# A change to a kernel

A Trainium2 kernel in Tile for eight cores. Each change is traced through the code before it is run; then its result is given, and at the end why.

## The inputs

From the reference program:

~~~python
D_MODEL = 1024
BATCH = 1
SEQ = 1024
DEPTH = 1
MIX_WIDTH = D_MODEL
SGU_GROUPS = 4
SGU_CH = D_MODEL // 8
SGU_WIDTH = SGU_GROUPS * SGU_CH
CHUNK = 128
DIFF_HEADS = 4
DIFF_QK_DIM = D_MODEL // 16
DIFF_V_DIM = 2 * DIFF_QK_DIM
DIFF_QK_WIDTH = DIFF_HEADS * 2 * DIFF_QK_DIM
DIFF_WIDTH = DIFF_HEADS * DIFF_V_DIM
Q_BLOCK = 128
IN_WIDTH = 2 * SGU_WIDTH + 2 * DIFF_QK_WIDTH + DIFF_WIDTH
MEM_LEN = 256
MEM_HEADS = 4
MEM_HEAD_DIM = D_MODEL // MEM_HEADS
MEM_WIDTH = MEM_HEADS * MEM_HEAD_DIM
N_GROUPS = 4
EXPERTS_PER_GROUP = 8
N_EXPERTS = N_GROUPS * EXPERTS_PER_GROUP
TOP_K = 2
D_EXPERT = D_MODEL // 2
EXPERT_BLOCK = 128
RMS_EPS = 1e-6
LN_EPS = 1e-5
kernel_name = "hymba_sgu_diffattn_alibi_memxattn_hmoe"
~~~

The reference program's inputs, by name, type and shape, before any split over the cores:

~~~text
x: bfloat16 [1, 1024, 1024]
mem: bfloat16 [1, 256, 1024]
norm_mix: bfloat16 [1, 1024]
w_in: bfloat16 [1, 1024, 2560]
sgu_ln_g: bfloat16 [1, 4, 128]
sgu_ln_b: bfloat16 [1, 4, 128]
sgu_w: bfloat16 [1, 4, 128, 128]
sgu_b: bfloat16 [1, 4, 128]
lambda_q1: bfloat16 [1, 64]
lambda_k1: bfloat16 [1, 64]
lambda_q2: bfloat16 [1, 64]
lambda_k2: bfloat16 [1, 64]
diff_subln: bfloat16 [1, 128]
w_out: bfloat16 [1, 1024, 1024]
norm_xq: bfloat16 [1, 1024]
norm_mem: bfloat16 [1, 1024]
w_q_mem: bfloat16 [1, 1024, 1024]
w_kv_mem: bfloat16 [1, 1024, 2048]
w_o_mem: bfloat16 [1, 1024, 1024]
norm_ffn: bfloat16 [1, 1024]
w_router_group: bfloat16 [1, 1024, 4]
b_router_group: bfloat16 [1, 4]
w_router_expert: bfloat16 [1, 1024, 32]
b_router_expert: bfloat16 [1, 32]
w_gate: bfloat16 [1, 32, 1024, 512]
w_up: bfloat16 [1, 32, 1024, 512]
w_down: bfloat16 [1, 32, 512, 1024]
norm_final: bfloat16 [1024]
~~~

## The kernel

This version passes the check below. Parts that the changes do not touch are left out, as marked.

~~~python
import numpy as np
import concourse.bass as bass
import concourse.tile as tile
from concourse import mybir
from contextlib import ExitStack
from concourse.replica_groups import get_cc_xor_peer_info
F32 = mybir.dt.float32
BF = mybir.dt.bfloat16
F16 = mybir.dt.float16
I32 = mybir.dt.int32
ACT = mybir.ActivationFunctionType
ALU = mybir.AluOpType
AX = mybir.AxisListType
ENG = mybir.EngineType
G8 = [list(range(8))]
C = 24
C0 = 16
C1 = C - C0
A2A = "R p S f -> S p R f"
# ... lines 20 to 23 left out
    with tc.manual_schedule(engines={ENG.PE, ENG.Activation, ENG.DVE, ENG.Pool, ENG.SP}):
        body(tc, ins, outs)
def body(tc, ins, outs):
    nc = tc.nc
    pid_sp = nc.sync.partition_id()
    pid_pl = nc.gpsimd.partition_id()
    with ExitStack() as es:
        cst = es.enter_context(tc.sbuf_pool(name="cst", bufs=1))
        wts = es.enter_context(tc.sbuf_pool(name="wts", bufs=1))
# ... lines 33 to 35 left out
        pA = esA.enter_context(tc.sbuf_pool(name="pA", bufs=1))
        def k4(shape, dt, name):
            return pA.tile(shape, dt, tag="k4", bufs=4, name=name)
        def ps(shape=(128, 512), dt=F32):
            return psp.tile(list(shape), dt, tag="ps", bufs=8, name="pst")
        def small(shape, dt=F32, name="sm"):
            return act.tile(list(shape), dt, name=name)
        def load(dst, src, after=None, **kw):
            d = nc.sync.dma_start(out=dst, in_=src, **kw)
            if after is not None:
                tc.add_manual_dep(d.ins, after.ins.name,
                                  mybir.DependencyInfo(mybir.DependencyClass.Sync, mybir.DependencyReason.DATA), reason="pace")
            return d
        dummy = cst.tile([128, 1], F32, name="dummy")
        def mark():
            return nc.gpsimd.memset(dummy[:], 0.0)
        def bigw(name):
            return wts.tile([128, 8, 1024], BF, tag="bigw", bufs=4, name=name)
        def w8(name, shape):
            return wts.tile(shape, BF, tag="w8", bufs=3, name=name)
# ... lines 56 to 59 left out
        w_in = ins["w_in"][0].rearrange("(k p) n -> p k n", p=128)
        w_qk = bigw("w_qk")
        gl = cst.tile([29, 128], BF, name="gl")
        sgw = wts.tile([128, 4, 128], BF, name="sgw")
        lng = pA.tile([128, 512], BF, name="lng")
        lnb = pA.tile([128, 512], BF, name="lnb")
# ... lines 66 to 78 left out
        w_uv = bigw("w_uv")
        mem = k4([128, 2, 1024], BF, "mem")
        load(mem[:], ins["mem"][0].rearrange("(m p) d -> p m d", p=128))
        w_kv = wts.tile([128, 8, 256], BF, name="w_kv")
# ... lines 83 to 91 stand in the diff
        idf = cst.tile([128, 128], F32, name="idf")
        nc.gpsimd.memset(idf[:], 1.0)
        nc.gpsimd.affine_select(out=idf[:], in_=idf[:], compare_op=ALU.is_equal, fill=0.0, base=0,
# ... lines 95 to 97 left out
        idb = cst.tile([128, 128], BF, name="idb")
        nc.vector.tensor_copy(idb[:], idf[:])
        idh = cst.tile([128, 128], F16, name="idh")
        nc.vector.tensor_copy(idh[:], idf[:])
        def powm(out, in_, eps):
# ... lines 103 to 109 stand in the diff
            for _ in range(n):
                nc.tensor.matmul(p[:, :w], wz[:, 0:128], wz[:, :w], start=True, stop=True)
        junk = act.tile([128, 1024], BF, name="junk")
        def sq(src, n, ms):
            nc.scalar.activation(junk[:, :src.shape[-1]], src, ACT.Square, scale=float(n) ** -0.5, accum_out=ms)
        def mm(out, pairs, start=True, stop=True, chk=False):
            n = len(pairs)
            for i, (l, r) in enumerate(pairs):
                nc.tensor.matmul(out, l, r, start=(start and i == 0), stop=(stop and i == n - 1), skip_group_check=chk)
        def split(hi, lo, src):
            nc.scalar.copy(hi, src)
            nc.vector.tensor_tensor(out=lo, in0=src, in1=hi, op=ALU.subtract)
# ... lines 122 to 130 stand in the diff
                    k = 4 * q + j
                    gsplit(out[0][:, k], out[1][:, k], pp[j % 2][:, 128 * (j // 2):128 * (j // 2) + 128], g[:, k:k + 1])
        def hilo(name):
# ... lines 134 to 141 stand in the diff
        warm(30)
        pg = ps((128, 1024), BF)
        nc.tensor.transpose(pg[:, 0:8], gmx[:], idb[0:8, 0:8])
        gTm = cst.tile([128, 8], F32, name="gTm")
        nc.vector.tensor_copy(gTm[:], pg[:, 0:8])
        ms = small([128, 1], name="msx")
        sq(x[:], 1024, ms[:])
        powm(ms[:], ms[:], 1e-6)
# ... lines 150 to 155 stand in the diff
        nc.vector.tensor_copy(bias[:], ioi[:])
        nc.vector.tensor_scalar(out=bias[:], in0=bias[:], scalar1=pc[:, 0:1], scalar2=None, op0=ALU.mult)
        nc.gpsimd.affine_select(out=bias[:, 896:1024], in_=bias[:, 896:1024], compare_op=ALU.is_ge, fill=-1e30,
                                base=0, pattern=[[-1, 128]], channel_multiplier=1)
        tri = cst.tile([128, 128], BF, name="tri")
# ... lines 161 to 168 stand in the diff
                for b, (p, off) in enumerate(((pq, 0), (pk, 512))):
                    for h in range(4):
                        nc.tensor.matmul(p[:, 128 * h:128 * h + 128], w_qk[:, k, off + 128 * h:off + 128 * h + 128], hT[t][:, k],
                                         start=(k == 0 and t == 0 and h == 0), stop=(k == 7 and t == 1 and h == 3),
                                         skip_group_check=True)
# ... lines 174 to 177 left out
        g_mem, g_xq, g_ffn = gT[:, 0:8], gT[:, 8:16], gT[:, 16:24]
        sgbT = gT[:, 25:29]
# ... lines 180 to 187 stand in the diff
                nc.scalar.activation(hi, src, ACT.Copy, scale=sc)
                nc.vector.scalar_tensor_tensor(out=lo, in0=src, scalar=sc, in1=hi, op0=ALU.mult, op1=ALU.subtract)
        Q = pA.tile([128, 8, 128], BF, name="Q")
# ... lines 191 to 194 left out
        with tc.collective(replica_groups=G8, shared_outs=[Q[:], K[:], KL[:], V[:], KV[:]], sems=3) as cc:
            s_qk, s_v, s_kv = cc.sems
            qh, ql, kh, kl = qk
# ... lines 198 to 206 stand in the diff
            pv = p[:].rearrange("p (h d) -> p h d", h=4)
            nc.scalar.copy(vd[:, 0::2, 0], pv)
            nc.vector.tensor_tensor(out=vd[:, 0::2, 1], in0=pv, in1=vd[:, 0::2, 0], op=ALU.subtract)
            nc.vector.tensor_copy(vd[:, 1::2], vd[:, 0::2])
            cc.remote_dma_broadcast_einops(V[:].rearrange("p r a d -> p r (a d)"), vd[:].rearrange("p r a d -> p r (a d)"),
# ... lines 212 to 230 stand in the diff
                p = ps()
                mm(p[:], [(hT[i][:, k], w_uv[:, k, 512 - 512 * n:1024 - 512 * n]) for k in range(8) for i in range(2)])
                nc.scalar.activation((gv[:].rearrange("p g c -> p (g c)"), uu[:])[n], p[:], ACT.Gelu)
            osend = [None]
            st = {}
            def S(i):
# ... lines 237 to 240 left out
                for c in range(nch):
# ... lines 242 to 244 left out
                    mm(p[:, :w], [(Q[:, i], K[:, kb]), (Q[0:64, i], KL[:, kb])])
                    nc.vector.tensor_tensor_reduce(out=sb[:, 512 * c:512 * c + w], in0=p[:, :w],
                                                   in1=bias[:, 1024 - nk + 512 * c:1024 - nk + 512 * c + w],
# ... lines 248 to 254 stand in the diff
            def T(i):
                pr, sm = st[i]
                nk = (i + 1) * 128
                pT = ps((128, 1024), F16)
                for b in range(i + 1):
                    nc.tensor.transpose(pT[:, 128 * b:128 * b + 128], pr[:, 128 * b:128 * b + 128], idh[:])
                pts = pA.tile([128, 1024], F16, tag="pts", bufs=2, name="pts")
# ... lines 262 to 268 stand in the diff
                if i == 7:
                    osend[0] = pA.tile([128, 8, 128], F32, tag="mo", bufs=2, name="osend")
                po = ps((128, 128))
                mm(po[:], [(pts[:, 128 * b:128 * b + 128], V[:, b, a]) for b in range(i + 1) for a in range(2)])
                nc.scalar.activation(osend[0][:, i], po[:], ACT.Copy, scale=co[:])
            def mem_norm(dgs):
                for q in range(2):
                    pp = ps(), ps()
# ... lines 277 to 301 left out
            def sgu_w():
                pw = ps((128, 1024), BF)
                for g in range(4):
                    nc.tensor.transpose(pw[:, 128 * g:128 * g + 128], sgw[:, g], idb[:])
                nc.scalar.copy(wsT[:].rearrange("p g t -> p (g t)"), pw[:, :512])
                nc.gpsimd.affine_select(out=wsT[:], in_=wsT[:], compare_op=ALU.is_ge, fill=0.0, base=0,
                                        pattern=[[0, 4], [1, 128]], channel_multiplier=-1)
            mv = small([128, 4, 2], name="mv")
            lr = small([128, 4], name="lr")
            def sgu_stats():
                st6 = small([128, 4, 6], name="st6")
                for g in range(4):
                    nc.vector.bn_stats(out=st6[:, g], in_=gv[:, g])
                    nc.vector.bn_aggr(out=mv[:, g], in_=st6[:, g])
                nc.gpsimd.tensor_copy(lr[:], mv[:, :, 1])
                powm(lr[:], lr[:], 1e-5)
            def sgu_ln():
                for g in range(4):
                    nc.vector.tensor_scalar(out=gv[:, g], in0=gv[:, g], scalar1=mv[:, g, 0:1], scalar2=lr[:, g:g + 1],
                                            op0=ALU.subtract, op1=ALU.mult)
                nc.gpsimd.tensor_tensor(out=vnf, in0=vnf, in1=lng[:], op=ALU.mult)
                nc.gpsimd.tensor_tensor(out=vnf, in0=vnf, in1=lnb[:], op=ALU.add)
            def sgu_mm():
# ... lines 325 to 329 left out
                for g in range(4):
                    sl = slice(128 * g, 128 * g + 128)
                    nc.vector.scalar_tensor_tensor(out=ao[:, sl], in0=p[:, sl], scalar=sgbT[:, g:g + 1], in1=uu[:, sl],
                                                   op0=ALU.add, op1=ALU.mult)
            cT = hilo("cT")
            def a_T():
                p = ps()
# ... lines 337 to 350 stand in the diff
            ld = small([128, 2], name="ld")
            nc.vector.tensor_reduce(out=ld[:], in_=lp[:], axis=AX.X, op=ALU.add)
            le = small([128, 2], name="le")
# ... lines 354 to 380 stand in the diff
        T(2)
        S(0)
        P(2)
        T(1)
# ... lines 385 to 438 stand in the diff
            for n in range(2):
# ... lines 440 to 447 stand in the diff
            return o, r
        xT = hilo("xT")
# ... lines 450 to 453 left out
        qT = hilo("qT")
        oT = (pA.tile([128, 8, 128], BF, tag="qk", bufs=4, name="oTh"), pA.tile([128, 8, 128], BF, tag="qk", bufs=4, name="oTl"))
# ... lines 456 to 468 stand in the diff
            for R in (2 * hd, 2 * hd + 1):
                prs += [(qT[0][:, R], KV[:, R, 0]), (qT[0][:, R], KV[:, R, 1]), (qT[1][:, R], KV[:, R, 0])]
# ... lines 471 to 484 left out
        def mD(hd):
            p = ps((128, 256))
            for j in range(2):
                R = 2 * hd + j
                mm(p[:, 128 * j:128 * j + 128],
                   [(KV[:, R, 2 + a, 128 * m:128 * m + 128], mpT[:, 2 * hd + m]) for m in range(2) for a in range(2)])
            sl = slice(2 * hd, 2 * hd + 2)
            split(oT[0][:, sl], oT[1][:, sl], p[:].rearrange("p (j t) -> p j t", j=2))
        def mE(hd):
            for n in range(2):
                sl = slice(512 * n, 512 * n + 512)
# ... lines 496 to 508 stand in the diff
        mB(3)
        mC(2)
# ... lines 511 to 517 left out
        mE(2)
        tT = hilo("tT")
# ... lines 520 to 532 stand in the diff
        nc.vector.tensor_scalar(out=gmask[:, :, 0], in0=lg[:, 0:4], scalar1=gm[:], scalar2=-1e30, op0=ALU.is_lt, op1=ALU.mult)
        el = small([128, 4, 8], name="el")
        nc.vector.tensor_tensor(out=el[:], in0=lg[:, 4:36].rearrange("p (g e) -> p g e", g=4),
                                in1=gmask[:].broadcast_to([128, 4, 8]), op=ALU.add)
        elf = el[:].rearrange("p g e -> p (g e)")
        m8 = small([128, 8], name="m8")
# ... lines 539 to 579 stand in the diff
        gsum = small([128, 1], name="gsum")
        nc.scalar.activation(gex[:], lg[:, 0:4], ACT.Exp, bias=gneg[:], accum_out=gsum[:])
        dl = small([128, 1], name="dl")
# ... lines 583 to 595 left out
        W = small([128, 32], name="W")
        nc.vector.tensor_scalar(out=W[:], in0=oh1[:], scalar1=w1[:], scalar2=None, op0=ALU.mult)
        nc.vector.scalar_tensor_tensor(out=W[:], in0=oh2[:], scalar=w2[:], in1=W[:], op0=ALU.mult, op1=ALU.add)
        Wv = W[:].rearrange("p (r e) -> p e r", e=4)
# ... lines 600 to 659 stand in the diff
                mm(pc_[n][:], [(cm0[:, e], y0r[:, e, sl])], start=(e == 0), stop=False)
            for n in range(2):
# ... lines 662 to 707 stand in the diff
~~~

## The check

Each version is built for the chip and then run in the instruction-level simulator with its race detector on. The run must end, and the outputs must be finite and agree with the reference within bounds. A version can fail by a data race, a semaphore race, a deadlock, NaN or inf, wrong values, a read of memory that it has not written, or a refusal by the build. The simulator fills memory that was never written with NaN and refuses most reads of bytes that still belong to an earlier tile. Tile gives a tile its slot at its first write; tiles of one tag take their slots in the order in which the code first writes them, while other ready work may be reordered; a deadlock over slots is found when the kernel is built. The race detector takes semaphore waits and drains, with what follows from them, as order. Queue order serves between TensorE's matmuls and transposes, except in the row-tile case below; on another engine it does not order a compute instruction's write after an earlier compute instruction's read, whatever the distance. It also counts as data races, when nothing orders them, two engines on one PSUM bank and 32-partition quadrant, reads included; two matmuls from different row tiles of one tiling mode into one bank and quadrant; and two Pool instructions in which different Q7 cores both read or both write the same 16 partitions, the cores being counted from each operand's start partition. A wait on an engine's compute instruction covers its earlier compute instructions. Most reads of SBUF or PSUM bytes last written under another tensor's name are refused, padding included.

## Change 1, to the kernel above

~~~diff
--- before.py
+++ after.py
@@ -83,9 +83,14 @@
         wkv_d = ins["w_kv_mem"][0].rearrange("(k p) n -> p k n", p=128)
         load(w_kv[:, :, 0:128], wkv_d[:, :, bass.ds(pid_sp * 128, 128)])
         load(w_kv[:, :, 128:256], wkv_d[:, :, bass.ds(pid_sp * 128 + 1024, 128)])
+        load(sgw[:], ins["sgu_w"][0].rearrange("g t s -> t g s"))
+        load(lng[:], ins["sgu_ln_g"][0].rearrange("g c -> (g c)").partition_broadcast(128))
+        load(lnb[:], ins["sgu_ln_b"][0].rearrange("g c -> (g c)").partition_broadcast(128))
+        load(w_uv[:, 0:4], w_in[:, 0:4, 0:1024])
+        load(w_uv[:, 4:8], w_in[:, 4:8, 0:1024])
         tab = np.zeros((8, 4), np.float32)
         for c in range(8):
-            tab[c] = [2.0 ** (-2.0 * (c // 2 + 1)), 1.0 - c % 2, float(c % 2), 0.0]
+            tab[c, 0] = 2.0 ** (-2.0 * (c // 2 + 1))
         tabd = nc.inline_tensor(tab, name="core_table")
         pc = cst.tile([128, 4], F32, name="pc")
         nc.gpsimd.dma_start(out=pc[:], in_=tabd[bass.ds(pid_pl, 1), :].rearrange("a b -> (a b)").partition_broadcast(128))
@@ -103,7 +108,7 @@
             n = out.free_size() if callable(out.free_size) else out.free_size
             nc.gpsimd.tensor_scalar(out=out, in0=in_, scalar1=eps, scalar2=None, op0=ALU.add)
             nc.gpsimd.tensor_tensor(out=out, in0=out, in1=mhalf[:, 0:n], op=ALU.pow)
-        wz = cst.tile([128, 512], BF, name="wz")
+        wz = cst.tile([128, 128], BF, name="wz")
         nc.gpsimd.memset(wz[:], 0.0)
         def warm(n, w=128):
             p = ps()
@@ -122,9 +127,11 @@
         def gsplit(hi, lo, src, g):
             nc.scalar.activation(hi, src, ACT.Copy, scale=g)
             nc.vector.scalar_tensor_tensor(out=lo, in0=src, scalar=g, in1=hi, op0=ALU.mult, op1=ALU.subtract)
-        def banked(out, make, g):
+        def banked(out, make, g, mid=None):
             for q in range(2):
                 pp = ps(), ps()
+                if q and mid:
+                    mid()
                 for j in range(4):
                     make(4 * q + j, pp[j % 2][:, 128 * (j // 2):128 * (j // 2) + 128])
                 for j in range(4):
@@ -134,8 +141,8 @@
             return (act.tile([128, 8, 128], BF, tag="hlh", bufs=2, name=name + "h"),
                     act.tile([128, 8, 128], BF, tag="hll", bufs=2, name=name + "l"))
         def diag(r, name):
-            dh = pA.tile([128, 128], BF, tag="dh", bufs=2, name=name + "h")
-            dl = pA.tile([128, 128], BF, tag="dl", bufs=2, name=name + "l")
+            dh = pA.tile([128, 128], BF, tag="dh", bufs=3, name=name + "h")
+            dl = pA.tile([128, 128], BF, tag="dl", bufs=3, name=name + "l")
             nc.vector.tensor_scalar(out=dh[:], in0=idf[:], scalar1=r, scalar2=None, op0=ALU.mult)
             nc.vector.scalar_tensor_tensor(out=dl[:], in0=idf[:], scalar=r, in1=dh[:], op0=ALU.mult, op1=ALU.subtract)
             return dh[:], dl[:]
@@ -150,6 +157,9 @@
         dg = diag(ms[:], "dgx")
         hT = hilo("hT")
         banked(hT, lambda k, p: mm(p, [(x[:, 128 * k:128 * k + 128], d) for d in dg]), gTm)
+        mm_ = small([128, 2], name="msm")
+        for m in range(2):
+            sq(mem[:, m], 1024, mm_[:, m:m + 1])
         ioi = k4([128, 1024], I32, "ioi")
         nc.gpsimd.iota(ioi[:], pattern=[[1, 1024]], base=-896, channel_multiplier=-1)
         bias = pA.tile([128, 1024], F32, name="bias")
@@ -161,8 +171,12 @@
         nc.gpsimd.memset(tri[:], 1.0)
         nc.gpsimd.affine_select(out=tri[:], in_=tri[:], compare_op=ALU.is_gt, fill=0.0, base=0,
                                 pattern=[[1, 128]], channel_multiplier=-1)
+        onesb = cst.tile([128, 128], BF, name="onesb")
+        nc.gpsimd.memset(onesb[:], 1.0)
         ioc_i = cst.tile([128, C], I32, name="ioc_i")
         nc.gpsimd.iota(ioc_i[:], pattern=[[1, C]], base=0, channel_multiplier=0)
+        powm(mm_[:], mm_[:], 1e-6)
+        dgm = [diag(mm_[:, m:m + 1], "dgm%d" % m) for m in range(2)]
         pq, pk = ps(), ps()
         for k in range(8):
             for t in range(2):
@@ -180,8 +194,8 @@
         gsub = cst.tile([128, 1], F32, name="gsub")
         nc.vector.tensor_scalar(out=gsub[:], in0=gT[:, 24:25], scalar1=0.8, scalar2=None, op0=ALU.mult)
         qk = [pA.tile([64, 8, 128], BF, tag="qk", bufs=4, name="qk%d" % i) for i in range(4)]
-        for b, p in ((0, pq), (2, pk)):
-            for s in range(2):
+        for s in range(2):
+            for b, p in ((0, pq), (2, pk)):
                 src = p[64 * s:64 * s + 64].rearrange("p (h t) -> p h t", h=4)
                 hi, lo = qk[b][:, s::2], qk[b + 1][:, s::2]
                 sc = 0.125 if b == 0 else 1.0
@@ -198,9 +212,6 @@
             for o, i in ((Q[0:64], qh), (K[0:64], kh), (K[64:128], kh), (Q[64:128], ql), (KL[:], kl)):
                 cc.remote_dma_broadcast_einops(o, i[:], remote_sem=s_qk, rearrange=A2A)
             cc.wait_inc(s_qk, 80, acquire=[Q[:], K[:], KL[:]])
-            m_qk = mark()
-            load(w_uv[:, 0:4], w_in[:, 0:4, 0:1024], after=m_qk)
-            load(w_uv[:, 4:8], w_in[:, 4:8, 0:1024])
             vd = pA.tile([128, 8, 2, 128], BF, tag="vo", name="vd")
             p = ps()
             mm(p[:], [(hT[i][:, k], w_v[:, k]) for k in range(8) for i in range(2)])
@@ -212,19 +223,12 @@
                                            remote_sem=s_v, rearrange=A2A)
             cc.wait_inc(s_v, 16, acquire=[V[:]])
             m_v = mark()
-            load(sgw[:], ins["sgu_w"][0].rearrange("g t s -> t g s"), after=m_v)
-            load(lng[:], ins["sgu_ln_g"][0].rearrange("g c -> (g c)").partition_broadcast(128))
-            load(lnb[:], ins["sgu_ln_b"][0].rearrange("g c -> (g c)").partition_broadcast(128))
             w_out = bigw("w_out")
             wo_d = ins["w_out"][0].rearrange("(k p) n -> p k n", p=128)
-            load(w_out[:, 0:4], wo_d[:, 0:4])
+            load(w_out[:, 0:4], wo_d[:, 0:4], after=m_v)
             load(w_out[:, 4:8], wo_d[:, 4:8])
-            mm_ = small([128, 2], name="msm")
             mnh = pA.tile([128, 8, 256], BF, tag="mo", bufs=2, name="mnh")
             mnl = pA.tile([128, 8, 256], BF, tag="mo", bufs=2, name="mnl")
-            for m in range(2):
-                sq(mem[:, m], 1024, mm_[:, m:m + 1])
-            powm(mm_[:], mm_[:], 1e-6)
             gv = pA.tile([128, 4, 128], F32, name="gv")
             uu = pA.tile([128, 512], F32, name="uu")
             def gate(n):
@@ -248,7 +252,7 @@
                                                    scale=1.0, scalar=-3e38, op0=ALU.add, op1=ALU.max, accum_out=mxs[:, c:c + 1])
                 nmx = small([128, 1], name="nmx%d" % i)
                 nc.vector.tensor_reduce(out=nmx[:], in_=mxs[:, :nch], axis=AX.X, op=ALU.max, negate=True)
-                pr = pA.tile([128, 1024], F16, tag="pr", bufs=3, name="pr")
+                pr = pA.tile([128, 1024], F16, tag="pr", bufs=2, name="pr")
                 sm = small([128, 1], name="smx%d" % i)
                 nc.scalar.activation(pr[:, :nk], sb[:, :nk], ACT.Exp, bias=nmx[:], accum_out=sm[:])
                 st[i] = [pr, sm]
@@ -262,7 +266,6 @@
                 nc.vector.tensor_copy(pts[:, :nk], pT[:, :nk])
                 co = small([128, 1], name="co%d" % i)
                 nc.vector.reciprocal(co[:], sm[:])
-                nc.vector.tensor_tensor(out=co[:], in0=co[:], in1=sgn[:], op=ALU.mult)
                 st[i] = [pts, co]
             def P(i):
                 pts, co = st[i]
@@ -337,14 +340,17 @@
                 for j in range(4):
                     nc.tensor.transpose(p[:, 128 * j:128 * j + 128], ao[:, 128 * j:128 * j + 128], idf[:])
                 split(cT[0][:, 0:4], cT[1][:, 0:4], p[:].rearrange("p (j t) -> p j t", j=4))
-            mem_norm([diag(mm_[:, m:m + 1], "dgm%d" % m) for m in range(2)])
+            mem_norm(dgm)
+            gate(0)
+            sgu_w()
             mem_k()
+            sgu_stats()
             mem_v()
             cc.remote_dma_broadcast_einops(KV[:].rearrange("p r a d -> p r (a d)"), kvs[:].rearrange("p a d -> p (a d)"),
                                            remote_sem=s_kv, repeat="R p f -> S p R f")
             cc.wait_inc(s_kv, 16, acquire=[KV[:]])
             m_kv = mark()
-            gate(0)
+            sgu_ln()
             gate(1)
             lp = small([128, 2, 64], name="lp")
             nc.vector.tensor_tensor(out=lp[:], in0=lamv[:, 0::2], in1=lamv[:, 1::2], op=ALU.mult)
@@ -354,27 +360,23 @@
             nc.scalar.activation(le[:], ld[:], ACT.Exp)
             lam = small([128, 1], name="lam")
             nc.vector.tensor_tensor(out=lam[:], in0=le[:, 0:1], in1=le[:, 1:2], op=ALU.subtract)
-            nc.vector.tensor_scalar(out=lam[:], in0=lam[:], scalar1=0.2, scalar2=pc[:, 2:3], op0=ALU.add, op1=ALU.mult)
-            sgn = small([128, 1], name="sgn")
-            nc.vector.tensor_tensor(out=sgn[:], in0=pc[:, 1:2], in1=lam[:], op=ALU.subtract)
+            nc.vector.tensor_scalar(out=lam[:], in0=lam[:], scalar1=0.2, scalar2=-1.0, op0=ALU.add, op1=ALU.mult)
             S(7)
+            sgu_mm()
             S(6)
-        sgu_w()
-        sgu_stats()
+        a_T()
         T(7)
         S(5)
         P(7)
         T(6)
         S(4)
         P(6)
-        sgu_ln()
         T(5)
         S(3)
         P(5)
         T(4)
         S(2)
         P(4)
-        sgu_mm()
         T(3)
         S(1)
         P(3)
@@ -385,54 +387,66 @@
         T(0)
         P(1)
         P(0)
-        a_T()
         w_q = bigw("w_q")
         wq_d = ins["w_q_mem"][0].rearrange("(k p) n -> p k n", p=128)
         load(w_q[:, 0:4], wq_d[:, 0:4], after=m_kv)
         load(w_q[:, 4:8], wq_d[:, 4:8])
+        w_o = bigw("w_o")
+        wom_d = ins["w_o_mem"][0].rearrange("(k p) n -> p k n", p=128)
+        load(w_o[:, 0:4], wom_d[:, 0:4])
+        load(w_o[:, 4:8], wom_d[:, 4:8])
         orecv = pA.tile([128, 8, 128], F32, tag="vo", name="orecv")
         with tc.collective(replica_groups=G8, shared_outs=[orecv[:]], sems=1) as cc:
             (recv,) = cc.sems
             cc.remote_dma_broadcast_einops(orecv[:], osend[0][:], remote_sem=recv, rearrange=A2A)
             cc.wait_inc(recv, 16, acquire=[orecv[:]])
             m_o = mark()
-        w_o = bigw("w_o")
-        wom_d = ins["w_o_mem"][0].rearrange("(k p) n -> p k n", p=128)
-        load(w_o[:, 0:4], wom_d[:, 0:4], after=m_o)
-        load(w_o[:, 4:8], wom_d[:, 4:8])
         brt = cst.tile([128, 36], BF, name="brt")
-        load(brt[:, 0:4], ins["b_router_group"][0].partition_broadcast(128))
+        load(brt[:, 0:4], ins["b_router_group"][0].partition_broadcast(128), after=m_o)
         load(brt[:, 4:36], ins["b_router_expert"][0].partition_broadcast(128))
         w_r = wts.tile([128, 8, 36], BF, name="w_r")
         load(w_r[:, :, 0:4], ins["w_router_group"][0].rearrange("(k p) n -> p k n", p=128))
         load(w_r[:, :, 4:36], ins["w_router_expert"][0].rearrange("(k p) n -> p k n", p=128))
+        gffr = cst.tile([128, 1024], BF, name="gffr")
+        load(gffr[:], ins["norm_ffn"][0].partition_broadcast(128))
         wg_d = ins["w_gate"][0].rearrange("e (k p) f -> e p k f", p=128)
         wu_d = ins["w_up"][0].rearrange("e (k p) f -> e p k f", p=128)
         wd_d = ins["w_down"][0].rearrange("e (k p) f -> e p k f", p=128)
         WE = {}
-        def load_expert(e, after=None):
-            wgu = bigw("wgu")
-            wd = w8("wd", [128, 4, 1024])
-            for t, d in ((wgu[:, :, 0:512], wg_d), (wgu[:, :, 512:1024], wu_d), (wd[:], wd_d)):
-                load(t, d[bass.ds(pid_sp * 4 + e, 1)].rearrange("o p k f -> p (o k) f"), after=after)
-            WE[e] = (wgu, wd)
+        def load_expert(e, parts="gud"):
+            if "g" in parts:
+                WE[e] = [bigw("wgu"), None]
+            if "d" in parts:
+                WE[e][1] = w8("wd", [128, 4, 1024])
+            for c, d in (("g", wg_d), ("u", wu_d), ("d", wd_d)):
+                if c in parts:
+                    t = {"g": WE[e][0][:, :, 0:512], "u": WE[e][0][:, :, 512:1024], "d": WE[e][1] and WE[e][1][:]}[c]
+                    load(t, d[bass.ds(pid_sp * 4 + e, 1)].rearrange("o p k f -> p (o k) f"))
         load_expert(0)
         px = ps(), ps()
         for n in range(2):
             sl = slice(512 * n, 512 * n + 512)
             mm(px[n][:], [(cT[i][:, k], w_out[:, k, sl]) for k in range(4) for i in range(2)], stop=False)
+        warm(32)
         oo = k4([128, 4, 128], F32, "oo")
-        nc.vector.tensor_tensor(out=oo[:], in0=orecv[:, 0::2], in1=orecv[:, 1::2], op=ALU.add)
         oms = small([128, 4], name="oms")
+        for h in range(2):
+            nc.vector.scalar_tensor_tensor(out=oo[:, 2 * h:2 * h + 2], in0=orecv[:, 4 * h + 1:4 * h + 4:2], scalar=lam[:],
+                                           in1=orecv[:, 4 * h:4 * h + 4:2], op0=ALU.mult, op1=ALU.add)
         for g in range(4):
             sq(oo[:, g], 128, oms[:, g:g + 1])
         powm(oms[:], oms[:], 1e-6)
         for g in range(4):
-            nc.vector.tensor_scalar(out=oo[:, g], in0=oo[:, g], scalar1=oms[:, g:g + 1], scalar2=None, op0=ALU.mult)
-        p = ps()
+            if g % 2:
+                nc.scalar.activation(oo[:, g], oo[:, g], ACT.Copy, scale=oms[:, g:g + 1])
+            else:
+                nc.vector.tensor_scalar(out=oo[:, g], in0=oo[:, g], scalar1=oms[:, g:g + 1], scalar2=None, op0=ALU.mult)
+        pp = ps(), ps()
         for g in range(4):
-            nc.tensor.transpose(p[:, 128 * g:128 * g + 128], oo[:, g], idf[:])
-        gsplit(cT[0][:, 4:8], cT[1][:, 4:8], p[:].rearrange("p (j t) -> p j t", j=4), gsub[:])
+            nc.tensor.transpose(pp[g // 2][:, 128 * (g % 2):128 * (g % 2) + 128], oo[:, g], idf[:])
+        for h in range(2):
+            sl = slice(4 + 2 * h, 6 + 2 * h)
+            gsplit(cT[0][:, sl], cT[1][:, sl], pp[h][:, 0:256].rearrange("p (j t) -> p j t", j=2), gsub[:])
         def residual(px, lhs, w, ks, res, name, gcols, tT):
             o = act.tile([128, 1024], F32, tag="big", bufs=2, name=name)
             ms2 = small([128, 2], name="ms_" + name)
@@ -440,8 +454,10 @@
                 sl = slice(512 * n, 512 * n + 512)
                 mm(px[n][:], [(lhs[i][:, k], w[:, k, sl]) for k in ks for i in range(2)], start=False)
                 nc.vector.tensor_tensor(out=o[:, sl], in0=px[n][:], in1=res[:, sl], op=ALU.add)
-                sq(o[:, sl], 1024, ms2[:, n:n + 1])
-            banked(tT, lambda k, p: nc.tensor.transpose(p, o[:, 128 * k:128 * k + 128], idf[:]), gcols)
+                if n == 0:
+                    sq(o[:, sl], 1024, ms2[:, 0:1])
+            banked(tT, lambda k, p: nc.tensor.transpose(p, o[:, 128 * k:128 * k + 128], idf[:]), gcols,
+                   mid=lambda: sq(o[:, 512:1024], 1024, ms2[:, 1:2]))
             r = small([128, 1], name="r_" + name)
             nc.vector.tensor_tensor(out=r[:], in0=ms2[:, 0:1], in1=ms2[:, 1:2], op=ALU.add)
             powm(r[:], r[:], 1e-6)
@@ -456,13 +472,18 @@
         mp = pA.tile([128, 4, 256], F16, tag="qk", bufs=4, name="mp")
         mpT = pA.tile([128, 8, 128], F16, tag="qk", bufs=4, name="mpT")
         px2 = []
-        def mA(hd):
-            p = ps((128, 256))
-            for j in range(2):
-                jj = 2 * hd + j
-                mm(p[:, 128 * j:128 * j + 128], [(w_q[:, k, 128 * jj:128 * jj + 128], xT[t][:, k]) for k in range(8) for t in range(2)])
-            sl = slice(2 * hd, 2 * hd + 2)
-            split(qT[0][:, sl], qT[1][:, sl], p[:].rearrange("p (j t) -> p j t", j=2))
+        def mA(hp):
+            p = ps()
+            for k in range(8):
+                for t in range(2):
+                    for j in range(4):
+                        jj = 4 * hp + j
+                        nc.tensor.matmul(p[:, 128 * j:128 * j + 128], w_q[:, k, 128 * jj:128 * jj + 128], xT[t][:, k],
+                                         start=(k == 0 and t == 0 and j == 0), stop=(k == 7 and t == 1 and j == 3),
+                                         skip_group_check=True)
+            for a in range(2):
+                sl = slice(4 * hp + 2 * a, 4 * hp + 2 * a + 2)
+                split(qT[0][:, sl], qT[1][:, sl], p[:, 256 * a:256 * a + 256].rearrange("p (j t) -> p j t", j=2))
         def mB(hd):
             p = ps((128, 256))
             prs = []
@@ -496,13 +517,11 @@
                 mm(px2[n][:], [(oT[i][:, k], w_o[:, k, sl]) for k in (2 * hd, 2 * hd + 1) for i in range(2)],
                    start=(hd == 0), stop=False)
         mA(0)
+        load_expert(2)
         mA(1)
         mB(0)
-        mA(2)
         mB(1)
         mC(0)
-        mA(3)
-        load_expert(2)
         mB(2)
         mC(1)
         mD(0)
@@ -520,13 +539,16 @@
         x2, r2 = residual(px2, oT, w_o, (6, 7), x1, "x2", g_ffn, tT)
         esA.close()
         pC = es.enter_context(tc.sbuf_pool(name="pC", bufs=1, reuse_waits="tile"))
+        x2g = act.tile([128, 1024], F32, tag="big", bufs=2, name="x2g")
         tb = pC.tile([128, 1024], BF, name="tb")
-        gfin = pC.tile([128, 1024], BF, name="gfin")
+        for n in range(2):
+            sl = slice(512 * n, 512 * n + 512)
+            nc.gpsimd.tensor_tensor(out=x2g[:, sl], in0=x2[:, sl], in1=gffr[:, sl], op=ALU.mult)
         p = ps((128, 36))
         mm(p[:], [(tT[i][:, k], w_r[:, k]) for k in range(8) for i in range(2)])
         lg = small([128, 36], name="lg")
         nc.vector.scalar_tensor_tensor(out=lg[:], in0=p[:], scalar=r2[:], in1=brt[:], op0=ALU.mult, op1=ALU.add)
-        nc.scalar.activation(tb[:], x2[:], ACT.Copy, scale=r2[:])
+        nc.scalar.activation(tb[:], x2g[:], ACT.Copy, scale=r2[:])
         gm = small([128, 1], name="gm")
         nc.vector.tensor_reduce(out=gm[:], in_=lg[:, 0:4], axis=AX.X, op=ALU.max)
         gmask = small([128, 4, 1], name="gmask")
@@ -539,41 +561,89 @@
         nc.vector.max(out=m8[:], in_=elf)
         ab = pC.tile([128, 32], BF, name="ab")
         nc.vector.tensor_scalar(out=ab[:], in0=elf, scalar1=m8[:, 1:2], scalar2=None, op0=ALU.is_ge)
-        p = ps((128, 32))
         warm(12)
-        mm(p[:], [(tri[:], ab[:])])
+        prk = ps((128, 64))
+        nc.tensor.matmul(prk[:, 0:32], tri[:], ab[:], start=True, stop=True)
+        nc.tensor.matmul(prk[:, 32:64], onesb[:], ab[:], start=True, stop=True)
         warm(8)
         slot = small([128, 32], name="slot")
-        nc.vector.scalar_tensor_tensor(out=slot[:], in0=p[:], scalar=1.0, in1=ab[:], op0=ALU.add, op1=ALU.mult)
+        nc.vector.scalar_tensor_tensor(out=slot[:], in0=prk[:, 0:32], scalar=1.0, in1=ab[:], op0=ALU.add, op1=ALU.mult)
         ioc = cst.tile([128, C], F32, name="ioc")
         nc.gpsimd.tensor_scalar(out=ioc[:], in0=ioc_i[:], scalar1=1.0, scalar2=None, op0=ALU.add)
-        D = pC.tile([128, 4, 8, C], BF, name="D")
+        D0 = pC.tile([128, 4, 8, C0], BF, name="D0")
+        D1 = pC.tile([128, 4, 8, C1], BF, name="D1")
         slv = slot[:].rearrange("p (s e) -> p e s", e=4)
-        for e in range(4):
-            nc.vector.tensor_tensor(out=D[:, e], in0=slv[:, e].unsqueeze(2).broadcast_to([128, 8, C]),
-                                    in1=ioc[:].unsqueeze(1).broadcast_to([128, 8, C]), op=ALU.is_equal)
-        xs = pC.tile([128, 4, 8, 8, C], BF, name="xs")
-        xr = pC.tile([128, 4, 8, 8, C], BF, name="xr")
-        with tc.collective(replica_groups=G8, shared_outs=[xr[:]], sems=4) as cc:
+        def onehot(D, e, lo, n):
+            nc.vector.tensor_tensor(out=D[:, e], in0=slv[:, e].unsqueeze(2).broadcast_to([128, 8, n]),
+                                    in1=ioc[:, lo:lo + n].unsqueeze(1).broadcast_to([128, 8, n]), op=ALU.is_equal)
+        gfin = pC.tile([128, 1024], BF, name="gfin")
+        xs0 = pC.tile([128, 4, 8, 8, C0], BF, name="xs0")
+        xr0 = pC.tile([128, 4, 8, 8, C0], BF, name="xr0")
+        xs1 = pC.tile([128, 8, 4, 8, C1], BF, name="xs1")
+        xr1 = pC.tile([128, 8, 4, 8, C1], BF, name="xr1")
+        cnt = small([128, 32], name="cnt")
+        cntr = small([1, 8, 4], name="cntr")
+        ys1 = pC.tile([8 * C1, 4, 1024], BF, name="ys1")
+        with tc.collective(replica_groups=G8, shared_outs=[xr0[:], xr1[:], cntr[:]], sems=6) as cc:
             for e in range(4):
-                for dp in range(4):
-                    pp = ps((128, 2 * 8 * C))
-                    for j in range(2):
-                        dt = 2 * dp + j
-                        mm(pp[:, 192 * j:192 * j + 192], [(tb[:, 128 * dt:128 * dt + 128], D[:, e].rearrange("p s c -> p (s c)"))])
-                    for j in range(2):
-                        dt = 2 * dp + j
-                        src = pp[:, 192 * j:192 * j + 192].rearrange("p (s c) -> p s c", s=8)
-                        if dp % 2:
-                            nc.scalar.activation(xs[:, e, :, dt], src, ACT.Copy, scale=g_ffn[:, dt:dt + 1])
-                        else:
-                            nc.vector.tensor_scalar(out=xs[:, e, :, dt], in0=src, scalar1=g_ffn[:, dt:dt + 1], scalar2=None, op0=ALU.mult)
-                cc.remote_dma_broadcast_einops(xr[:, e].rearrange("p r k c -> p r (k c)"), xs[:, e].rearrange("p r k c -> p r (k c)"),
+                onehot(D0, e, 0, C0)
+                for q in range(2):
+                    p = ps()
+                    for j in range(4):
+                        dt = 4 * q + j
+                        nc.tensor.matmul(p[:, 128 * j:128 * j + 128], tb[:, 128 * dt:128 * dt + 128],
+                                         D0[:, e].rearrange("p s c -> p (s c)"), start=True, stop=True)
+                    src = p[:].rearrange("p (k s c) -> p s k c", k=4, s=8)
+                    if q:
+                        nc.scalar.copy(xs0[:, e, :, 4 * q:4 * q + 4], src)
+                    else:
+                        nc.vector.tensor_copy(xs0[:, e, :, 4 * q:4 * q + 4], src)
+                if e == 0:
+                    nc.vector.tensor_copy(cnt[:], prk[:, 32:64])
+                cc.remote_dma_broadcast_einops(xr0[:, e].rearrange("p r k c -> p r (k c)"), xs0[:, e].rearrange("p r k c -> p r (k c)"),
                                                remote_sem=cc.sems[e], rearrange=A2A)
-                cc.wait_inc(cc.sems[e], 16, acquire=[xr[:, e]])
+                cc.wait_inc(cc.sems[e], 16, acquire=[xr0[:, e]])
+            cc.remote_dma_broadcast_einops(cntr[:], cnt[0:1].rearrange("p (s e) -> p s e", s=8), remote_sem=cc.sems[4], rearrange=A2A)
+            cc.wait_inc(cc.sems[4], 16, acquire=[cntr[:]])
+            HC, YS = {}, {}
+            def GU(e):
+                wgu, wd = WE[e]
+                hc = pC.tile([128, 4, 8 * C0], BF, tag="hc", bufs=2, name="hc")
+                pgt, put = ps(), ps()
+                for p, o in ((pgt, 0), (put, 512)):
+                    for m in range(4):
+                        f = o + 128 * m
+                        mm(p[:, 128 * m:128 * m + 128], [(wgu[:, k, f:f + 128], xr0[:, e, :, k]) for k in range(8)])
+                sg = pC.tile([128, 512], F32, tag="sg", bufs=2, name="sg")
+                nc.scalar.activation(sg[:], pgt[:], ACT.Silu)
+                nc.vector.tensor_tensor(out=hc[:].rearrange("p m c -> p (m c)"), in0=put[:], in1=sg[:], op=ALU.mult)
+                HC[e] = hc
+            GU(0)
+            for e in range(4):
+                onehot(D1, e, C0, C1)
+            for dt in range(8):
+                p = ps((128, 32 * C1))
+                nc.tensor.matmul(p[:], tb[:, 128 * dt:128 * dt + 128], D1[:].rearrange("p e s c -> p (e s c)"), start=True, stop=True)
+                src = p[:].rearrange("p (e s c) -> p s e c", e=4, s=8)
+                if dt % 2:
+                    nc.scalar.copy(xs1[:, :, :, dt], src)
+                else:
+                    nc.vector.tensor_copy(xs1[:, :, :, dt], src)
+            cc.remote_dma_broadcast_einops(xr1[:].rearrange("p r e k c -> p r (e k c)"), xs1[:].rearrange("p r e k c -> p r (e k c)"),
+                                           remote_sem=cc.sems[5], rearrange=A2A)
+            cc.wait_inc(cc.sems[5], 16, acquire=[xr1[:]])
             m_x = mark()
         load(gfin[:], ins["norm_final"][:].partition_broadcast(128), after=m_x)
-        load_expert(3)
+        load_expert(3, "gu")
+        nc.gpsimd.memset(ys1[:], 0.0)
+        flg = small([1, 8], I32, name="flg")
+        flf = small([1, 8], name="flf")
+        nc.vector.tensor_reduce(out=flf[:, 0:4], in_=cntr[:].rearrange("p r e -> p e r"), axis=AX.X, op=ALU.max)
+        nc.vector.tensor_reduce(out=flf[:, 4:5], in_=cnt[0:1], axis=AX.X, op=ALU.max)
+        nc.vector.tensor_copy(flg[:, 0:5], flf[:, 0:5])
+        TIER = (ENG.PE, ENG.Activation, ENG.DVE)
+        filled = [nc.values_load(flg[:, e:e + 1], engines=TIER, min_val=0, max_val=128) for e in range(4)]
+        most = nc.values_load(flg[:, 4:5], min_val=0, max_val=128)
         gneg = small([128, 1], name="gneg")
         nc.vector.tensor_scalar(out=gneg[:], in0=gm[:], scalar1=-1.0, scalar2=None, op0=ALU.mult)
         gex = small([128, 4], name="gex")
@@ -600,60 +670,84 @@
         dwc = pC.tile([128, 4, 8, C0], BF, name="dwc")
         dwd = pC.tile([128, 4, 8, C1], BF, name="dwd")
         for e in range(4):
-            nc.gpsimd.tensor_tensor(out=dwc[:, e], in0=D[:, e, :, 0:C0], in1=Wv[:, e].unsqueeze(2).broadcast_to([128, 8, C0]), op=ALU.mult)
-            nc.gpsimd.tensor_tensor(out=dwd[:, e], in0=D[:, e, :, C0:C], in1=Wv[:, e].unsqueeze(2).broadcast_to([128, 8, C1]), op=ALU.mult)
-        cm0 = pC.tile([128, 4, 128], BF, name="cm0")
-        cm1 = pC.tile([64, 4, 128], BF, name="cm1")
+            nc.gpsimd.tensor_tensor(out=dwc[:, e], in0=D0[:, e], in1=Wv[:, e].unsqueeze(2).broadcast_to([128, 8, C0]), op=ALU.mult)
+            nc.gpsimd.tensor_tensor(out=dwd[:, e], in0=D1[:, e], in1=Wv[:, e].unsqueeze(2).broadcast_to([128, 8, C1]), op=ALU.mult)
+        cm0 = pC.tile([8 * C0, 4, 128], BF, name="cm0")
+        cm1 = pC.tile([8 * C1, 4, 128], BF, name="cm1")
         def combine_mats():
-            p0 = ps((128, 1024), BF)
-            for e in range(4):
-                nc.tensor.transpose(p0[:, 128 * e:128 * e + 128], dwc[:, e].rearrange("p r c -> p (r c)"), idb[:])
-            nc.vector.tensor_copy(cm0[:].rearrange("p e t -> p (e t)"), p0[:, :512])
-            p1 = ps((128, 1024), BF)
-            for e in range(4):
-                nc.tensor.transpose(p1[0:64, 128 * e:128 * e + 128], dwd[:, e].rearrange("p r c -> p (r c)"), idb[:])
-            nc.vector.tensor_copy(cm1[:].rearrange("p e t -> p (e t)"), p1[0:64, :512])
-        y0r = pC.tile([128, 4, 1024], BF, name="y0r")
-        y1r = pC.tile([64, 4, 1024], BF, name="y1r")
-        HC = {}
+            for cm, dw, n in ((cm0, dwc, 8 * C0), (cm1, dwd, 8 * C1)):
+                p0 = ps((128, 1024), BF)
+                for e in range(4):
+                    nc.tensor.transpose(p0[0:n, 128 * e:128 * e + 128], dw[:, e].rearrange("p r c -> p (r c)"), idb[:])
+                nc.vector.tensor_copy(cm[:].rearrange("p e t -> p (e t)"), p0[0:n, :512])
+        y0r = pC.tile([8 * C0, 4, 1024], BF, name="y0r")
+        y1r = pC.tile([8 * C1, 4, 1024], BF, name="y1r")
         pc_ = []
-        def GU(e):
-            wgu, wd = WE[e]
-            hc = pC.tile([128, 4, 8 * C], BF, tag="hc", bufs=2, name="hc")
-            for m2 in range(2):
-                pgt, put = ps((128, 2 * 8 * C)), ps((128, 2 * 8 * C))
-                for p, o in ((pgt, 0), (put, 512)):
-                    for j in range(2):
-                        f = o + 128 * (2 * m2 + j)
-                        mm(p[:, 192 * j:192 * j + 192], [(wgu[:, k, f:f + 128], xr[:, e, :, k]) for k in range(8)])
-                sg = pC.tile([128, 2 * 8 * C], F32, tag="sg", bufs=2, name="sg")
-                nc.scalar.activation(sg[:], pgt[:], ACT.Silu)
-                sgv = sg[:].rearrange("p (m r c) -> p m r c", m=2, r=8)
-                puv = put[:].rearrange("p (m r c) -> p m r c", m=2, r=8)
-                for j in range(2):
-                    m = 2 * m2 + j
-                    for (a, b, lo, n) in ((0, C0, 0, 128), (C0, C, 128, 64)):
-                        nc.vector.tensor_tensor(out=hc[:, m, lo:lo + n].rearrange("p (r c) -> p r c", r=8),
-                                                in0=puv[:, j, :, a:b], in1=sgv[:, j, :, a:b], op=ALU.mult)
-            HC[e] = hc
         def DN(e, cc):
             wgu, wd = WE[e]
-            hc = HC[e]
             ys0 = pC.tile([128, 1024], BF, tag="ys0", bufs=2, name="ys0")
-            ys1 = pC.tile([64, 1024], BF, tag="ys1", bufs=2, name="ys1")
             for n in range(2):
                 sl = slice(512 * n, 512 * n + 512)
                 p = ps()
-                mm(p[:], [(hc[:, m, 0:128], wd[:, m, sl]) for m in range(4)])
-                nc.scalar.copy(ys0[:, sl], p[:])
+                mm(p[:], [(HC[e][:, m], wd[:, m, sl]) for m in range(4)])
+                if n:
+                    nc.vector.tensor_copy(ys0[:, sl], p[:])
+                else:
+                    nc.scalar.copy(ys0[:, sl], p[:])
             cc.remote_dma_broadcast_einops(y0r[:, e], ys0[:], remote_sem=cc.sems[e], rearrange="R (S c) f -> S (R c) f")
-            for n in range(2):
-                sl = slice(512 * n, 512 * n + 512)
-                p = ps()
-                mm(p[0:64], [(hc[:, m, 128:192], wd[:, m, sl]) for m in range(4)])
-                nc.vector.tensor_copy(ys1[:, sl], p[0:64])
-            cc.remote_dma_broadcast_einops(y1r[:, e], ys1[:], remote_sem=cc.sems[e], rearrange="R (S c) f -> S (R c) f")
+        def TIER1(e, cc):
+            wgu, wd = WE[e]
+            n1 = 8 * C1
+            with tc.If(filled[e] > C0):
+                hc = pC.tile([128, 4, n1], BF, tag="hc1", name="hc1")
+                pgt, put = ps(), ps()
+                for p, o in ((pgt, 0), (put, 512)):
+                    for m in range(4):
+                        f = o + 128 * m
+                        mm(p[:, n1 * m:n1 * m + n1], [(wgu[:, k, f:f + 128], xr1[:, :, e, k]) for k in range(8)])
+                sg = pC.tile([128, 4 * n1], F32, tag="sg1", name="sg1")
+                nc.scalar.activation(sg[:], pgt[:, 0:4 * n1], ACT.Silu)
+                nc.vector.tensor_tensor(out=hc[:].rearrange("p m c -> p (m c)"), in0=put[:, 0:4 * n1], in1=sg[:], op=ALU.mult)
+                for n in range(2):
+                    sl = slice(512 * n, 512 * n + 512)
+                    p = ps()
+                    mm(p[0:n1], [(hc[:, m], wd[:, m, sl]) for m in range(4)])
+                    if n:
+                        nc.vector.tensor_copy(ys1[:, e, sl], p[0:n1])
+                    else:
+                        nc.scalar.copy(ys1[:, e, sl], p[0:n1])
+            cc.remote_dma_broadcast_einops(y1r[:, e], ys1[:, e], remote_sem=cc.sems[e], rearrange="R (S c) f -> S (R c) f")
             cc.wait_inc(cc.sems[e], 32, acquire=[y0r[:, e], y1r[:, e]])
+        def SPILL():
+            wgu, wd = WE[0]
+            with tc.If(most > C):
+                tbT = pC.tile([128, 8, 128], BF, tag="tbT", name="tbT")
+                p = ps((128, 1024), BF)
+                for k in range(8):
+                    nc.tensor.transpose(p[:, 128 * k:128 * k + 128], tb[:, 128 * k:128 * k + 128], idb[:])
+                nc.vector.tensor_copy(tbT[:].rearrange("p k t -> p (k t)"), p[:])
+                wov = small([128, 32], name="wov")
+                nc.vector.tensor_scalar(out=wov[:], in0=slot[:], scalar1=float(C), scalar2=None, op0=ALU.is_gt)
+                nc.vector.tensor_tensor(out=wov[:], in0=wov[:], in1=W[:], op=ALU.mult)
+                with tc.For_i(0, 32) as ex:
+                    for t, d in ((wgu[:, :, 0:512], wg_d), (wgu[:, :, 512:1024], wu_d), (wd[:], wd_d)):
+                        nc.sync.dma_start(out=t, in_=d[bass.ds(ex, 1)].rearrange("o p k f -> p (o k) f"))
+                    wcol = pC.tile([128, 1], F32, tag="wcol", name="wcol")
+                    nc.vector.tensor_copy(wcol[:], wov[:, bass.ds(ex, 1)])
+                    hc = pC.tile([128, 4, 128], BF, tag="hcs", name="hcs")
+                    pgt, put = ps(), ps()
+                    for p, o in ((pgt, 0), (put, 512)):
+                        for m in range(4):
+                            f = o + 128 * m
+                            mm(p[:, 128 * m:128 * m + 128], [(wgu[:, k, f:f + 128], tbT[:, k]) for k in range(8)])
+                    sg = pC.tile([128, 512], F32, tag="sgs", name="sgs")
+                    nc.scalar.activation(sg[:], pgt[:], ACT.Silu)
+                    nc.vector.tensor_tensor(out=hc[:].rearrange("p m c -> p (m c)"), in0=put[:], in1=sg[:], op=ALU.mult)
+                    for n in range(2):
+                        sl = slice(512 * n, 512 * n + 512)
+                        p = ps()
+                        mm(p[:], [(hc[:, m], wd[:, m, sl]) for m in range(4)])
+                        nc.vector.scalar_tensor_tensor(out=x2[:, sl], in0=p[:], scalar=wcol[:], in1=x2[:, sl], op0=ALU.mult, op1=ALU.add)
         def CB(e):
             for n in range(2):
                 sl = slice(512 * n, 512 * n + 512)
@@ -662,46 +756,52 @@
                 sl = slice(512 * n, 512 * n + 512)
                 mm(pc_[n][:], [(cm1[:, e], y1r[:, e, sl])], start=False, stop=(e == 3))
         with tc.collective(replica_groups=G8, shared_outs=[y0r[:], y1r[:]], sems=4) as cc:
-            GU(0)
             GU(1)
             DN(0, cc)
+            TIER1(0, cc)
+            SPILL()
+            load_expert(3, "d")
+            GU(2)
             combine_mats()
-            GU(2)
             DN(1, cc)
+            TIER1(1, cc)
             fa = bigw("fa")
             nc.gpsimd.memset(fa[:, 1:8], 0.0)
             GU(3)
             DN(2, cc)
+            TIER1(2, cc)
             pc_ += [ps(), ps()]
             CB(0)
-            CB(1)
             DN(3, cc)
+            TIER1(3, cc)
+        CB(1)
         CB(2)
-        CB(3)
         x3 = act.tile([128, 1024], F32, tag="big", bufs=2, name="x3")
         ms3 = small([128, 2], name="ms3")
-        for n in range(2):
-            sl = slice(512 * n, 512 * n + 512)
-            nc.vector.tensor_tensor(out=x3[:, sl], in0=pc_[n][:], in1=x2[:, sl], op=ALU.add)
-            sq(x3[:, sl], 1024, ms3[:, n:n + 1])
         r3 = small([128, 1], name="r3")
-        nc.vector.tensor_tensor(out=r3[:], in0=ms3[:, 0:1], in1=ms3[:, 1:2], op=ALU.add)
-        powm(r3[:], r3[:], 1e-6)
         fo = pC.tile([128, 1024], BF, name="fo")
-        nc.vector.scalar_tensor_tensor(out=fo[:], in0=x3[:], scalar=r3[:], in1=gfin[:], op0=ALU.mult, op1=ALU.mult)
-        with tc.collective(replica_groups=G8, shared_outs=[fa[:]], sems=1) as cc:
-            (recv,) = cc.sems
+        o = outs[0][0].rearrange("(r p) f -> p r f", p=128)
+        with tc.collective(replica_groups=G8, shared_outs=[fa[:]], sems=2) as cc:
+            CB(3)
+            for n in range(2):
+                sl = slice(512 * n, 512 * n + 512)
+                nc.vector.tensor_tensor(out=x3[:, sl], in0=pc_[n][:], in1=x2[:, sl], op=ALU.add)
+                sq(x3[:, sl], 1024, ms3[:, n:n + 1])
+            nc.vector.tensor_tensor(out=r3[:], in0=ms3[:, 0:1], in1=ms3[:, 1:2], op=ALU.add)
+            powm(r3[:], r3[:], 1e-6)
+            nc.vector.scalar_tensor_tensor(out=fo[:], in0=x3[:], scalar=r3[:], in1=gfin[:], op0=ALU.mult, op1=ALU.mult)
             for arm in tc.SwitchCoreId([ENG.Pool], n=256):
                 rank = arm.logical % 8
                 if rank:
                     to = get_cc_xor_peer_info(arm.logical, rank, node_id_4=arm.node_id_4)
-                    cc.remote_dma(fa[:, rank], fo[:], remote_sem=recv, pid=to.peer_pid, routing_id=to.peer_routing_id,
+                    cc.remote_dma(fa[:, rank], fo[:], remote_sem=cc.sems[rank // 4], pid=to.peer_pid, routing_id=to.peer_routing_id,
                                   dma_engine_mask=to.peer_dma_mask)
                 else:
-                    total = sum(bin(get_cc_xor_peer_info(arm.logical + r, r, node_id_4=arm.node_id_4).peer_dma_mask).count("1")
-                                for r in range(1, 8))
                     cc.wait_entry_barrier(synchronizes=[fo[:]])
-                    cc.wait_inc(recv, total, acquire=[fa[:]])
-        o = outs[0][0].rearrange("(r p) f -> p r f", p=128)
+                    for h, rr in ((0, range(1, 4)), (1, range(4, 8))):
+                        total = sum(bin(get_cc_xor_peer_info(arm.logical + r, r, node_id_4=arm.node_id_4).peer_dma_mask).count("1")
+                                    for r in rr)
+                        cc.wait_inc(cc.sems[h], total, acquire=[fa[:, rr[0]:rr[-1] + 1]])
         nc.sync.dma_start(out=o[:, 0], in_=fo[:])
-        nc.sync.dma_start(out=o[:, 1:8], in_=fa[:, 1:8])
+        nc.sync.dma_start(out=o[:, 1:4], in_=fa[:, 1:4])
+        nc.sync.dma_start(out=o[:, 4:8], in_=fa[:, 4:8])
~~~

### Trace

1. Hunks in order, no judgement.
- Loads of `sgw`, `lng`, `lnb`, `w_uv` move up; the table keeps column 0.
- `wz` shrinks to 128 columns. `banked` gains `mid`. Tag "dh"/"dl" goes from 2 to 3 buffers.
- `mm_` statistics and `dgm` move up; `onesb` is new; the `qk` loop is reordered.
- `m_qk` goes; `w_out` waits on `m_v`; "pr" drops to 2 buffers; `sgn` goes, and `lam` becomes negative.
- SGU calls and `a_T` move up; `w_o` loads before the attention exchange; `gffr` is new; `load_expert` takes parts.
- Attention norm is split over two banks; `mA` does four columns per bank; `load_expert(2)` moves up.
- `x2g` joins tag "big"; the dispatch is split into `D0/xs0/xr0` and `D1/xs1/xr1`; counts are exchanged.
- `TIER1` and `SPILL` are conditional; the final exchange uses two semaphores.

2. Does `warm` overrun the smaller `wz`? Printed calls are 30, 32, 12 and 8, all with the default `w=128`; `wz[:, :w]` ends at column 128. In range.

3. Third "dh" buffer: `dgx`, `dgm0`, `dgm1` are first written in that order and take three slots, so holding both `dgm` until `mem_norm(dgm)` blocks nothing. `mm_` is filled by `sq` on columns 0 and 1, then `powm` on Pool, then `diag`.

4. Early SGU. `gate(0)` writes `gv`, before `sgu_stats` and `sgu_ln`. `gate(1)` writes `uu`, before `sgu_mm`, and `a_T` follows. The definitions of `wsT`, `vnf` and `ao` are left out. "pr": S(7), S(6) fill two slots; S(5) follows T(7), whose transposes are the last readers of the first. Each later S has a T before it, down to S(0) after T(2).

5. Sign arithmetic: the old `co` carried 1 for even cores and -lam for odd ones. Now `lam = (le0-le1+0.2)*-1`, and `oo = orecv[odd]*lam + orecv[even]`. For h=0 the slices are 1,3 and 0,2; for h=1 they are 5,7 and 4,6. The shapes are [128,2,128] on both sides. Columns 1 and 2 of `pc` have no remaining printed reader.

6. `mA(hp)`: each bank holds 4x128 fp32 columns. Only `k==0,t==0,j==0` has start; j=1..3 then find cleared bits and overwrite, later k accumulate. The Trainium skill's PSUM page gives this idiom: one `first_mm` per bank, disjoint columns. Does ACT's copy of columns 256..511 run beside DVE's subtraction on 0..255 of one bank? Both touch one tile, and Tile serialises a same-bank pair of two engines within a tensor. That closes it.

7. `load_expert(2)` before `mA(1)`: does it deadlock? "bigw" has four slots: `w_qk`, `w_uv`, `w_out`, `w_q`; then `w_o` and `wgu0` reuse the first two. The call for expert 1 is left out; if it takes `w_out`'s slot, `wgu2` needs `w_q` released, which follows `mA(1)`. That load sits on SP. `mA(1)` waits on `xT` and on `w_q` loads that are earlier on SP, and nothing it needs is issued by SP later. It is a wait, not a cycle. `wgu3` later follows `w_o`, whose last use is in the `x2` residual; `fa` follows `wgu0`, last used in SPILL, before `fa` in the code.

8. Tag "big", two slots: `x1`, `x2`, `x2g`, `x3`. `x2g` needs `x1` gone; its last read is the `x2` residual. `x3` is first written by an instruction reading `x2`. Would it have to take `x2`'s slot? `x2` stays live through that add, while `x2g` ends at the `tb` activation. Slots are allocated from a free pool, so `x3` gets `x2g`'s slot. Strict rotation would be a cycle; nothing printed shows rotation.

9. Dispatch. `prk` holds ranks in 0:32 and counts in 32:64, each one start/stop matmul; the second clears bits only and data stay. `ioc` is 1..24: `D0` matches 1..16, `D1` 17..24. For q=0, four 128-column products fill a bank; the view `p s k c` is [128,8,4,16], equal to `xs0[:, e, :, 0:4]`. Tier 1: 4*8*8=256 columns, view [128,8,4,8], equal to `xs1[:, :, :, dt]`. The former `g_ffn` scale now comes from `gffr` in `x2g`, so scaling is applied once. Pool reads only SBUF there.

10. Semaphores: indices 0-3 for `xr0`, 4 for `cntr`, 5 for `xr1`, each waiting 16; `sems=6`. The count exchange has one partition and 16 bytes per destination. Every core sends e=0..3, then counts, then `xs1`, with waits in the same order, so no core waits for something its peer sends only afterwards.

11. Counts: `cnt` column is `s*4+e`; `cntr[r,e]` is what core r sends to local expert e; the max goes to `flg[:, e]`. Only columns 0:5 of `flf` and `flg` are written and read. `filled` registers exist on PE, ACT, DVE; the `TIER1` body uses just matmuls, ACT and DVE work. The remote sends stand outside the If. Skipped, `ys1` is still defined by `nc.gpsimd.memset(ys1[:], 0.0)`, on all 64 partitions and 4 experts. Executed, both halves of `ys1[:, e]` are written. The wait of 32 matches the sends of `y0r` and `y1r`.

12. SPILL overwrites `wgu0`/`wd0` after DN(0) and TIER1(0); `load_expert(3, "d")` follows it. `wov` selects slots above 24, and only `x2` is updated, before `x3` reads it. Its transposed `tbT` fills one 2 KiB bank in bf16. `most` is loaded for all engines, which the loop and its DMAs need.

13. Buffers: HC: GU(0), GU(1) take two; GU(2) follows DN(0), GU(3) follows DN(1). With `pc_` open, DN(3) and TIER1(3) take six banks: eight with `pc_`. CB runs 0,1,2,3, with start at 0 and stop at 3. `combine_mats` transposes [128,128] and [128,64] into 128 and 64 partitions, matching `cm0`, `cm1`.

14. Space: cst changes by -768+256+2048=+1536; pA by -2048+512=-1536. Persistent small tiles add a few hundred bytes. pC grows about 10 KiB, into the space pA left; the total is not formable from printed lines.

15. Final exchange: ranks 1-3 raise semaphore 0, 4-7 raise 1; the waits sum r over 1..3 and 4..7 and acquire `fa[:, 1:4]`, `fa[:, 4:8]`. The output DMAs read just those slices and `fo`. `fa[:, 0]` is never read. `fo` is written before the arms send it, inside the same collective.

16. Weighing: no printed line leads to a failure. What stays open is the slot choice for `x3`, the conditional blocks on three engines, and a small space growth. The riskiest new access is the unconditional send of `ys1[:, e]` after a conditional write, closed by the memset of `ys1`. The forecast is a pass.

Verdict before the run: it passes the check (chance of passing: 71 in 100).

### Result

The version passed the check.

## Why change 1 passed

A near version deadlocked:

~~~text
concourse.bass_interp.DeadlockException: Deadlock detected!
Tile wd_1699 (needed by I-1702, InstDMACopy from kernel.py::44) is waiting for a slot of tag 'w8' of pool 'wts' (bufs=3); all of that tag's slots are held by wd_1105, wd_1187, wd_969.
If the tiles on a line above must be live at the same time, raise bufs= for their tag or give some of them another tag.
Core 0, ins I-1762, InstTensorLoad from kernel.py::644 deadlocked waiting for instruction I-1702, InstDMACopy from kernel.py::44 to start in instruction I-1762
Core 0, ins I-1765, InstRegisterAlu from kernel.py::644 deadlocked waiting for instruction I-1762, InstTensorLoad from kernel.py::644 to start in instruction I-1765
[cut]
~~~

From that version to this one (the hunks that bear on the fault; 4 others are left out):

~~~diff
--- before.py
+++ after.py
@@ -416,10 +414,13 @@
         wd_d = ins["w_down"][0].rearrange("e (k p) f -> e p k f", p=128)
         WE = {}
-        def load_expert(e, after=None):
-            wgu = bigw("wgu")
-            wd = w8("wd", [128, 4, 1024])
-            for t, d in ((wgu[:, :, 0:512], wg_d), (wgu[:, :, 512:1024], wu_d), (wd[:], wd_d)):
-                load(t, d[bass.ds(pid_sp * 4 + e, 1)].rearrange("o p k f -> p (o k) f"), after=after)
-            WE[e] = (wgu, wd)
+        def load_expert(e, parts="gud"):
+            if "g" in parts:
+                WE[e] = [bigw("wgu"), None]
+            if "d" in parts:
+                WE[e][1] = w8("wd", [128, 4, 1024])
+            for c, d in (("g", wg_d), ("u", wu_d), ("d", wd_d)):
+                if c in parts:
+                    t = {"g": WE[e][0][:, :, 0:512], "u": WE[e][0][:, :, 512:1024], "d": WE[e][1] and WE[e][1][:]}[c]
+                    load(t, d[bass.ds(pid_sp * 4 + e, 1)].rearrange("o p k f -> p (o k) f"))
         load_expert(0)
         px = ps(), ps()
@@ -633,5 +635,5 @@
             m_x = mark()
         load(gfin[:], ins["norm_final"][:].partition_broadcast(128), after=m_x)
-        load_expert(3)
+        load_expert(3, "gu")
         nc.gpsimd.memset(ys1[:], 0.0)
         flg = small([1, 8], I32, name="flg")
@@ -759,4 +761,5 @@
             TIER1(0, cc)
             SPILL()
+            load_expert(3, "d")
             GU(2)
             combine_mats()
~~~

The place most easily broken is the split load of expert 3 around the new register loads. Tag "w8" has three slots, and the near version's message says that the tile `wd_1699` waited for one while `wd_1105`, `wd_1187` and `wd_969` held all three. There `load_expert(3)` allocated `wgu` and `wd` together, ahead of `values_load`. The `wd` DMA goes out on `nc.sync`; a `values_load` without `engines=`, as for `most`, takes SP too. The message has InstTensorLoad I-1762 waiting for that DMA, I-1702, to start. The three holders are the `wd` of experts 0 to 2, and the first in the code to have its last use is expert 0's, read in `DN(0, cc)`, in `TIER1(0, cc)` under a register condition, and in `SPILL()` under `tc.If(most > C)`. So the load waited for `SPILL()`, whose loop also issues its own DMAs into that `wd` on `nc.sync` and therefore needs `most` on SP, and SP's load of `most` sat behind the waiting DMA: a cycle.

Here `load_expert(3, "gu")` leaves `wd` out, and `load_expert(3, "d")` comes after `SPILL()`. No `w8` DMA that waits for one of those readers then stands before the register loads, and expert 0's readers come before it in the code. The "gu" part needs only a "bigw" slot, likely the one `w_o` gives up after the `x2` residual, before the routing. The rule comes from the message and from the `tc.manual_schedule` that lists SP: on an engine whose order is fixed so, a DMA waiting for a tag slot holds what follows it on its queue.

The trace in hindsight. The forecast was right, but step 12 only says that `load_expert(3, "d")` "follows it" and never asks why the load is split. No step counts tag "w8", which has three slots, against four experts' `wd`, and no step weighs a register load on SP behind a waiting DMA. The decisive risk was passed by; step 7 did the comparable count for "bigw", resting on the unprinted call for expert 1. Step 16's list of open points omits it. Step 14 is a partial sum. The pass settles step 8's slot for `x3` and the space, and the conditional blocks only as built and as far as this run's counts entered them; it says nothing of the chip, not run.

To carry over. When register loads and conditional blocks are added, list the DMAs queued before the register load on each engine it uses, and check that none waits for a tag slot whose last reader depends on that register.
